# A change to a kernel

A Trainium2 kernel in raw Bass. Each change is traced through the code before it is run; then its result is given, and at the end why.

## The inputs

From the reference program:

~~~python
D_MODEL = 1024
BATCH = 1
SEQ = 2048
DEPTH = 1
D_MIX = D_MODEL
D_ATTN = D_MIX // 2
D_POOL = D_MIX - D_ATTN
HEAD_DIM = 64
N_Q_HEADS = D_ATTN // HEAD_DIM
N_KV_HEADS = 2
Q_PER_KV = N_Q_HEADS // N_KV_HEADS
D_KV = N_KV_HEADS * HEAD_DIM
WINDOW = 128
BLOCK = 128
N_BUCKETS = 32
MAX_DISTANCE = 128
POOL_WINDOWS = (2, 4, 8, 16)
N_POOL_GROUPS = len(POOL_WINDOWS)
POOL_GROUP = D_POOL // N_POOL_GROUPS
D_IN = 2 * D_ATTN + 2 * D_KV + 2 * D_POOL
EPS = 1e-6
NEG = -1e30
D_A = D_MODEL
D_B = D_MODEL
D_MIX_2 = D_A + D_B
N_GROUPS_A = 8
N_HEADS_B = 8
HEAD_DIM_B = D_B // N_HEADS_B
CHUNK = 128
SHORT_CONV = 3
FILTER_EMB = 33
FILTER_HIDDEN = 64
DECAY_TARGET = 1e-2
FAST_DECAY_PCT = 0.3
SLOW_DECAY_PCT = 1.5
D_IN_2 = 4 * D_A + 3 * D_B
_drawn_inputs = setup_inputs
def setup_inputs(seed=0):
    out = dict(first_inputs(seed))
    for name, value in second_inputs(seed + 1).items():
        if name != "x":
            out[name + "_2"] = value
    return out
def setup_inputs(seed=0):
    import zlib
    import numpy as np
    out = dict(_drawn_inputs(seed))
    spreads = {}
    factors = {'attn_sink': 8.0,
     'conv_b_2': 200.0,
     'filt_w1_2': 179.26,
     'filt_b1_2': 200.0,
     'filt_freq1_2': 200.0,
     'filt_w2_2': 168.854,
     'filt_b2_2': 200.0,
     'filt_freq2_2': 200.0,
     'filt_w3_2': 164.152,
     'filt_b3_2': 200.0,
     'filt_freq3_2': 200.0,
     'filt_w_out_2': 157.571,
     'sgu_norm_w_2': 11.095,
     'sgu_norm_b_2': 27.904,
     'sgu_b_2': 5.165,
     'conv_w_2': 2.972,
     'hyena_skip_2': 3.103}
    for name, (base, spread) in spreads.items():
        noise = np.random.default_rng([zlib.crc32(name.encode()), seed]).standard_normal(out[name].shape)
        drawn = base * np.exp(spread * noise) if base else spread * noise
        out[name] = __import__('jax').numpy.asarray(drawn.astype(out[name].dtype))
    for name, factor in factors.items():
        out[name] = (out[name] * factor).astype(out[name].dtype)
    return out
~~~

## The kernel

This version passes the check below. Parts that the changes do not touch are left out, as marked.

~~~python
import math
from contextlib import ExitStack
import concourse.bass as bass
import numpy as np
from concourse import mybir
F32 = mybir.dt.float32
F32R = mybir.dt.float32r
ALU = mybir.AluOpType
ACT = mybir.ActivationFunctionType
AX_X = mybir.AxisListType.X
P = 128
D = 1024
S = 2048
# ... lines 14 to 828 left out
CH = 256
NCH = D // CH
# ... lines 831 to 1628 left out
def long_convolution(nc, A, CC, HP, KX, M, PS, kept, L, gx_d, u_d, ya_d, yb_d):
    with ExitStack() as ctx:
# ... lines 1631 to 1658 left out
        LAST = 2 * NCH - 1
# ... lines 1660 to 1677 left out
        def lag_of(cc):
            return 2 if cc == NCH - 1 else 1
# ... lines 1680 to 1700 left out
        au_done = sem("au_done")
        ut_done = sem("ut_done")
# ... lines 1703 to 1721 left out
        def _(sp):
# ... lines 1723 to 1739 left out
            def gate_half(n):
                ug, half = n // 2, n % 2
                if ug == LAST:
                    sp.wait_ge(kgen_done, 16 * NCH)
# ... lines 1744 to 1758 left out
            for cc in range(NCH):
# ... lines 1760 to 1762 left out
                if cc + 1 < NCH:
                    if cc + 2 < NCH:
# ... lines 1765 to 1792 left out
            sp.wait_ge(ya_stored[0], 16 * NCH)
        @block.gpsimd
        def _(g):
            for kq in range(16, 16 * NCH):
# ... lines 1797 to 1799 left out
        def _(s):
# ... lines 1801 to 1844 left out
            inputs_out(1)
            for cc in range(NCH):
                for p in range(16):
                    n = 16 * cc + p
                    bank, ks = banks_of(n)[0], KS[:, p % 3]
                    s.wait_ge(kf_done, n + 1)
                    if n >= 3:
                        s.wait_ge(pm_done, n - 2)
                    for to in range(2):
                        s.activation(ks[HID * to:HID * to + HID, 0], PS[0:HID, bank, :], ACT.Copy).then_inc(ks_done, 1)
                    for to in range(2):
                        s.activation(ks[HID * to:HID * to + HID, 1], PS[HID:P, bank, :], ACT.Copy,
                                     scale=1.0 - 2.0 * to).then_inc(ks_done, 1)
                    if p == 0:
                        s.wait_ge(ks_done, ks_count(n) - 1)
                        s.activation(ks[0:1, 1, 0:CH], PS[HID:HID + 1, bank, 0:CH], ACT.Copy, scale=-1.0).then_inc(ks_done, 1)
                    if p >= lag_of(cc):
                        inverse_out(n - lag_of(cc))
                    if p:
                        if cc + 1 < NCH:
                            absolute(n + 15)
                        elif p in (12, 13):
                            s.wait_ge(au_done, 64)
                            features_high(s, kept, L, p - 12, 1)
                if cc + 1 == NCH:
                    s.wait_ge(uf_done, 64)
                    inverse_out(16 * cc + 14)
                    weights_high(s, kept, L, 0)
                    weights_high(s, kept, L, 1)
                    inverse_out(16 * cc + 15)
                    s.wait_ge(pm_done, 64)
                    weights_high(s, kept, L, 2)
                    skip(2 * cc)
                    weights_high(s, kept, L, 3)
                    skip(2 * cc + 1)
                    for n in range(4, W_EARLY):
                        weights_high(s, kept, L, n)
                    continue
                absolute(16 * cc + 31)
                for n in range(16 * cc + 16 - lag_of(cc), 16 * cc + 16):
                    inverse_out(n)
                skip(2 * cc)
                inputs_out(2 * cc + 2)
                inputs_out(2 * cc + 3)
                skip(2 * cc + 1)
        @block.vector
        def _(v):
            v.memset(ONES, 1.0).then_inc(ones_set, 1)
            def weighted(kq):
                cc, j = kq // 16, kq % 16
                v.wait_ge(kgen_done, kq + 1)
                if cc:
                    v.wait_ge(decay_in[kq % 4], 16 * ((kq - 16) // 4 + 1))
                else:
                    v.wait_ge(decay_done, 2 * kq + 2)
                if j == 0 and cc >= 2:
                    v.wait_ge(ia_done, 8 * (cc - 1))
                out = KB[cc % 2][:, 512 * j:512 * j + 512]
                v.tensor_tensor(out.rearrange("p (c x) -> p x c", x=2), PS[:, sample_bank(kq), :].rearrange("p (x c) -> p x c", x=2),
                                DEC[kq % 4].rearrange("p (x c) -> p x c", x=2), ALU.mult).then_inc(k_weighted, 1)
            def summed(kq):
                cc, j = kq // 16, kq % 16
                if j:
                    v.wait_ge(kabs_done, kq + 1)
                    if j > 1:
                        v.wait_ge(kabs_added, 15 * cc + j - 1)
                    v.tensor_tensor(KSUM, KSUM, KABS[j % 2], ALU.add).then_inc(kabs_added, 1)
            def filter_turned(cc, groups):
                for g in groups:
                    n = 16 * cc + g
                    if g == 0:
                        v.wait_ge(kabs_done, 16 * cc + 16)
                    v.wait_ge(ak_done, n + 1)
                    v.transpose(KTC[cc % 2][:, 16 * g:16 * g + 16], PS[:, n % 4, :]).then_inc(kt_done, 1)
            def inputs_turned(ug):
                ct = ug % 2
                for g in range(4):
                    n = 4 * ug + g
                    v.wait_ge(au_done, 2 * n + 2)
                    if g == 0 and ct == 0 and ug:
# ... lines 1925 to 1934 stand in the diff
                v.wait_ge(l1_done, cc + 1)
                for ct in range(2):
                    v.tensor_scalar(RL[:, cc % 2, ct:ct + 1], PS[:, 6 + ct, 0:1], 1e-6, None, ALU.add).then_inc(l1_read, 1)
                v.wait_ge(l1_read, 2 * cc + 2)
                v.reciprocal(RL[:, cc % 2], RL[:, cc % 2]).then_inc(rl_done, 1)
            def gate(ug):
                cc = ug // 2
                v.wait_ge(rl_done, cc + 1)
                v.wait_ge(skipped, ug + 1)
                gu = gated(ug).rearrange("p (m i) -> p i m", i=32)
                for q in range(4):
                    v.wait_ge(ia_done, 4 * ug + q + 1)
                    v.scalar_tensor_tensor(out=gu[:, 8 * q:8 * q + 8], in0=PS[:, 4 + q, :].rearrange("p (i m) -> p i m", m=64),
                                           scalar=RL[:, cc % 2, ug % 2:ug % 2 + 1], in1=gu[:, 8 * q:8 * q + 8],
                                           op0=ALU.mult, op1=ALU.add).then_inc(yc_done, 1)
            def gate_product(ug):
                v.wait_ge(yc_done, 4 * ug + 4)
                for half in range(2):
                    if ug == LAST:
                        v.wait_ge(gx_last_in, 32)
                    else:
                        v.wait_ge(gx_in[half], 16 * (ug + 1))
                    part = gated(ug)[:, 1024 * half:1024 * half + 1024]
                    ins = v.tensor_tensor(part, part, gate_part(2 * ug + half), ALU.mult).then_inc(gx_used, 1)
                v.wait_ge(gx_used, 2 * ug + 2)
                v.sem_inc(ya_done, 1)
            for kq in range(16):
                weighted(kq)
                if kq > 1:
                    summed(kq - 2)
            filter_turned(0, range(0, 1))
            summed(14)
            filter_turned(0, range(1, 2))
            summed(15)
            filter_turned(0, range(2, 16))
            norm(0)
            inputs_turned(0)
            inputs_turned(1)
            for cc in range(NCH):
                for p in range(16):
                    n = 16 * cc + p
                    u, ks = PS[:, banks_of(n)[1], :], KS[:, p % 3]
                    v.wait_ge(uf_done, n + 1)
                    v.wait_ge(ks_done, ks_count(n))
                    if n:
                        v.wait_ge(y_done, n)
                    v.tensor_tensor(PM[:, 0], u, ks[:, 0], ALU.mult)
                    v.tensor_tensor(PM[0:HID, 1], u[HID:P], ks[0:HID, 1], ALU.mult)
                    v.tensor_tensor(PM[HID:P, 1], u[0:HID], ks[HID:P, 1], ALU.mult).then_inc(pm_done, 1)
                    v.wait_ge(pm_done, n + 1)
                    v.tensor_tensor(UTB[:, p], PM[:, 0].rearrange("p (y c) -> p y c", y=2),
                                    PM[:, 1].rearrange("p (y c) -> p y c", y=2), ALU.subtract).then_inc(y_done, 1)
                    if cc + 1 < NCH:
                        weighted(n + 16)
                        if p >= 2:
                            summed(n + 14)
                    elif p in (13, 14):
                        features_low(v, kept, L, p - 13, 1)
                if cc + 1 == NCH:
                    weights_low(v, kept, L, 0)
                    weights_low(v, kept, L, 1)
                    outputs_turned(2 * cc)
                    weights_low(v, kept, L, 2)
                    outputs_turned(2 * cc + 1)
                    weights_low(v, kept, L, 3)
                    gate(2 * cc)
                    gate_product(2 * cc)
                    gate(2 * cc + 1)
                    gate_product(2 * cc + 1)
                    for n in range(4, W_EARLY):
                        weights_low(v, kept, L, n)
                    continue
                if cc + 1 < NCH:
                    filter_turned(cc + 1, range(0, 1))
# ... lines 2009 to 2018 stand in the diff
                if cc + 1 < NCH:
                    inputs_turned(2 * cc + 2)
                gate_product(2 * cc)
                if cc + 1 < NCH:
                    inputs_turned(2 * cc + 3)
                gate(2 * cc + 1)
                gate_product(2 * cc + 1)
        @block.tensor
        def _(t):
            h3 = H3.rearrange("p (m i) -> p i m", i=32)
            u16 = UIN.rearrange("p (k i) -> p i k", i=16)
            def generate(kq):
                cc, j = kq // 16, kq % 16
                if j == 0:
                    if cc:
                        t.wait_ge(chunk_in[cc % 2], 32 * ((cc + 1) // 2))
                    else:
                        t.wait_ge(kept.first_in, 64)
                if kq >= 16:
                    t.wait_ge(k_weighted, kq)
                elif kq >= 2:
                    t.wait_ge(k_weighted, kq - 1)
                if j == 0 and cc >= 2:
                    t.wait_ge(yc_done, 8 * (cc - 1))
                if j == 0 and cc:
                    t.wait_ge(l1_read, 2 * cc)
                for x in range(2):
                    for d in range(2):
                        p = slice(HID * d, HID * d + HID)
                        ins = t.matmul(PS[p, sample_bank(kq), CH * x:CH * x + CH], h3[p, 2 * j + x], WOC[cc % 2][p],
                                       start=True, stop=True)
                ins.then_inc(kgen_done, 1)
            def filter_first(cc):
                t.wait_ge(k_weighted, 16 * cc + 16)
                if cc:
                    t.wait_ge(pm_done, 16 * cc)
                for g in range(16):
                    n = 16 * cc + g
                    if g >= 4:
                        t.wait_ge(kt_done, n - 3)
                    t.matmul(PS[:, n % 4, :], AF, KTC[cc % 2][:, 16 * g:16 * g + 16], start=True, stop=True).then_inc(ak_done, 1)
                ksum = KSUM.rearrange("p (c x) -> p x c", x=2)
                t.wait_ge(kabs_added, 15 * cc + 15)
                if cc:
                    t.wait_ge(z_done, 16 * cc)
                if not cc:
                    t.wait_ge(ones_set, 1)
                for x in range(2):
                    for ct in range(2):
                        ins = t.matmul(PS[:, 6 + ct, 0:1], ksum[:, x, P * ct:P * ct + P], ONES, start=(x == 0), stop=(x == 1))
                ins.then_inc(l1_done, 1)
            def inputs_turn(ug):
                t.wait_ge(uin_in, 16 * (ug + 1))
# ... lines 2072 to 2078 stand in the diff
                        t.wait_ge(ui_done, n - 1)
                    for r in range(4):
                        ins = t.transpose(PS[:, q % 2, P * r:P * r + P], u16[:, 4 * q + r], IDENT)
                    ins.then_inc(utr_done, 1)
            def inputs_first(ug):
                t.wait_ge(ui_done, 4 * ug + 4)
                for g in range(4):
                    n = 4 * ug + g
                    if g >= 2:
                        t.wait_ge(ut_done, n - 1)
                    for x in range(2):
                        t.matmul(PS[:, 2 * (g % 2) + x, :], AFU[:, x], UIC[:, 32 * g:32 * g + 32],
                                 start=True, stop=True).then_inc(au_done, 1)
            def inverse(n):
                bp = n % 16
                t.wait_ge(y_done, n + 1)
                if n:
                    t.wait_ge(z_done, n)
                if bp == 0:
                    t.wait_ge(l1_read, n // 8 + 2)
                    if n:
                        t.wait_ge(yc_done, n // 2)
                for x in range(2):
                    ins = t.matmul(PS[:, 6, CH * x:CH * x + CH], INV[:, 2 * bp + x], UTB[:, bp, x],
                                   start=True, stop=True)
                ins.then_inc(inv_done, 1)
            def second_stage(cc):
                t.wait_ge(kt_done, 16 * cc + 16)
                t.wait_ge(ut_done, 8 * cc + 8)
                def forms(p):
                    n = 16 * cc + p
                    if p >= 3:
                        t.wait_ge(pm_done, n - 2)
                    if p == 2 and cc:
                        t.wait_ge(yc_done, 8 * cc)
                    for src, bank, formed in ((KTB[cc % 2], banks_of(n)[0], kf_done), (UTB, banks_of(n)[1], uf_done)):
                        for x in range(2):
                            ins = t.matmul(PS[:, bank, CH * x:CH * x + CH], STRIP[:, 2 * p + x], src[:, p, x], start=True, stop=True)
                        ins.then_inc(formed, 1)
                forms(0)
                for p in range(16):
                    n = 16 * cc + p
                    if p + 1 < 16:
                        forms(p + 1)
                    if p >= lag_of(cc):
                        inverse(n - lag_of(cc))
                    if cc + 1 < NCH:
                        generate(n + 16)
                for n in range(16 * cc + 16 - lag_of(cc), 16 * cc + 16):
                    inverse(n)
            def inverse_first(ug):
                cc, ct = ug // 2, ug % 2
                t.wait_ge(it_done, 2 * ug + 2)
                t.wait_ge(z_done, 16 * cc + 16)
                t.wait_ge(l1_read, 2 * cc + (4 if cc + 1 < NCH else 2))
                it = KTB[cc % 2]
                for q in range(4):
                    if ct:
                        t.wait_ge(yc_done, 4 * ug - 3 + q)
                    for x in range(8):
                        i = 8 * q + x
                        ins = t.matmul(PS[:, 4 + q, HID * x:HID * x + HID], it[:, i // 2, i % 2, P * ct:P * ct + P], AI,
                                       start=True, stop=True)
                    ins.then_inc(ia_done, 1)
            for kq in range(16):
                generate(kq)
            t.wait_ge(const2_in, 16 * 5)
            filter_first(0)
            inputs_turn(0)
            inputs_first(0)
            inputs_turn(1)
            inputs_first(1)
            t.wait_ge(fc_in, 16)
            for cc in range(NCH):
                second_stage(cc)
                if cc + 1 == NCH:
                    t.wait_ge(pm_done, 64)
                    first_products(t, kept, L, PS, 0)
                    first_products(t, kept, L, PS, 1)
                    inverse_first(2 * cc)
                    first_products(t, kept, L, PS, 2)
                    inverse_first(2 * cc + 1)
                    for n in range(3, W_EARLY - 1):
                        first_products(t, kept, L, PS, n)
                    continue
                if cc + 1 < NCH:
                    filter_first(cc + 1)
                    inputs_turn(2 * cc + 2)
                inverse_first(2 * cc)
                if cc + 1 < NCH:
                    inputs_first(2 * cc + 2)
                    inputs_turn(2 * cc + 3)
                inverse_first(2 * cc + 1)
                if cc + 1 < NCH:
# ... lines 2173 to 2226 left out
def output(nc, A, HP, PS, kept, L, x1_d, ya_d, yb_d, out, o_stored):
    with ExitStack() as ctx:
# ... lines 2229 to 2247 left out
        def _(sp):
# ... lines 2249 to 2251 left out
            for b in range(2):
                sp.wait_ge(kept.ya_stored[b], 16 * NCH)
# ... lines 2254 to 2345 left out
        PS = ctx.enter_context(nc.psum_tensor("PS", [P, 8, 512], F32))
# ... lines 2347 to 2436 left out
def constants():
# ... lines 2438 to 2458 left out
    later = c["c_delta"].reshape(NCH, 1, 1, 1, CH)[1:]
# ... lines 2460 to 2489 left out
~~~

## The check

Each version is built for the chip and then run in the instruction-level simulator with its race detector on. The run must end, and the outputs must be finite and agree with the reference within bounds. A version can fail by a data race, a semaphore race, a deadlock, NaN or inf, wrong values, a read of memory that it has not written, or a refusal by the build. The simulator fills memory that was never written with NaN and refuses most reads of bytes that still belong to an earlier tile.

## Change 1, to the kernel above

~~~diff
--- before.py
+++ after.py
@@ -1925,10 +1925,10 @@
                         v.wait_ge(it_done, 2 * ug)
                     v.transpose(UTC[:, P * ct + 32 * g:P * ct + 32 * g + 32],
                                 PS[:, 2 * (g % 2):2 * (g % 2) + 2, :].rearrange("p x (c i) -> p c x i", i=16)).then_inc(ut_done, 1)
-            def outputs_turned(ug):
+            def outputs_turned(ug, halves=(0, 1)):
                 cc, ct = ug // 2, ug % 2
                 v.wait_ge(z_done, 16 * cc + 16)
-                for h in range(2):
+                for h in halves:
                     c = P * ct + 64 * h
                     v.transpose(KTC[cc % 2][:, c:c + 64], UTC[:, c:c + 64]).then_inc(it_done, 1)
             def norm(cc):
@@ -2009,10 +2009,11 @@
                     summed(16 * cc + 30)
                     filter_turned(cc + 1, range(1, 2))
                     summed(16 * cc + 31)
-                    filter_turned(cc + 1, range(2, 8))
-                outputs_turned(2 * cc)
-                if cc + 1 < NCH:
-                    filter_turned(cc + 1, range(8, 16))
+                    filter_turned(cc + 1, range(2, 6))
+                    outputs_turned(2 * cc, (0,))
+                    filter_turned(cc + 1, range(6, 11))
+                    outputs_turned(2 * cc, (1,))
+                    filter_turned(cc + 1, range(11, 16))
                     norm(cc + 1)
                 outputs_turned(2 * cc + 1)
                 gate(2 * cc)
@@ -2072,7 +2073,7 @@
                 if ug % 2 == 0:
                     t.wait_ge(kt_done, 8 * ug + 16)
                 else:
-                    t.wait_ge(ut_done, 4 * ug)
+                    t.wait_ge(ut_done, 4 * ug - 1)
                 for q in range(4):
                     n = 4 * ug + q
                     if q >= 2:
~~~

### Trace

1. The diff, hunk by hunk.
 - `outputs_turned(ug, halves=(0, 1))`: VectorE; reads `UTC`, writes `KTC[cc % 2]`, waits on `z_done`, increments `it_done` once per half.
 - VectorE main loop: `filter_turned(cc + 1, ...)` ranges become 2-6, 6-11 and 11-16, with the halves of `outputs_turned(2 * cc)` between them. `KTC`, `kt_done`, `it_done`; PSUM banks 0-3 through `PS[:, n % 4, :]`.
 - `inputs_turn`, odd `ug`: TensorE waits for `ut_done` at `4 * ug - 1` instead of `4 * ug`. It concerns PSUM banks 0-3.

2. Halves and counts. For ug = 0, half 0 covers columns 0-63 and half 1 covers columns 64-127, the same union as before. `it_done` still gains 2 per ug. `inverse_first(ug)` waits for `2 * ug + 2`, so for ug = 0 it needs both halves. `inputs_turned(2)` waits for `2 * ug` = 4, which is met by `outputs_turned(0)` and `outputs_turned(1)`, both earlier on VectorE. Both calls repeat `v.wait_ge(z_done, 16 * cc + 16)`, so the reads of `UTC` keep their wait. The one-element tuples `(0,)` and `(1,)` iterate properly.

3. Coverage of groups. The calls are 0, 1, 2-5, 6-10 and 11-15, making 16 transposes, so `kt_done` reaches 16(cc+1)+16. Dropping the inner `if cc + 1 < NCH` changes nothing, because the last trip leaves by `continue` and calls `outputs_turned(2 * cc)` with the default halves.

4. Can the new VectorE order deadlock? Half 0 now precedes groups 6 and 7. It needs `z_done` 16cc+16, which comes from the last `inverse_out(n)` on ScalarE. The matching `inverse(n)` calls end `second_stage(cc)` on TensorE, ahead of `filter_first(cc + 1)`. ScalarE issues `absolute(16 * cc + 31)` first, and the `summed` calls for it stand before half 0 on VectorE. No printed dependency leads back to groups 6 or 7. Half 1 comes later than before, but `inverse_first(2 * cc)` stands after `filter_first(cc + 1)` and `inputs_turn(2 * cc + 2)`, the latter needing all 16 groups anyway. No cycle appears.

5. Do the halves collide with the filter groups? With cc = 0, half 0 writes `KTC[0]` while `filter_turned(1, ...)` and `filter_first(1)` use `KTC[1]`. With cc = 1 the roles swap. `z_done` 16cc+16 follows the last inversion of chunk cc, which follows its last `forms`, so the TensorE reads of `KTB[cc % 2]` are over. The halves touch no PSUM. This hunk closes on the `cc % 2` index and the `z_done` wait.

6. The lowered wait, at the place where it stands. `inputs_turned(ug)` increments `ut_done` once per g and reads `PS[:, 2 * (g % 2):2 * (g % 2) + 2, :]`: g = 0 and 2 read banks 0,1; g = 1 and 3 read banks 2,3. For ug = 1 the new wait is 3, so g = 0, 1, 2 of ug 0 are finished and g = 3 may still be reading banks 2,3. `inputs_turn(1)` writes `PS[:, q % 2, ...]`, banks 0,1 only. Those writes are safe, because the last reader of banks 0,1 was g = 2. VectorE is strict FIFO, so count 3 identifies those three.

7. What else did count 4 protect? The next user of banks 2,3 on TensorE is `inputs_first(1)`: `t.matmul(PS[:, 2 * (g % 2) + x, :], ...)`. Its waits are:
 - `t.wait_ge(ui_done, 4 * ug + 4)` = 8 at the start.
 - g = 0, n = 4: no `ut_done` wait; writes banks 0,1.
 - g = 1, n = 5: no `ut_done` wait, since `if g >= 2` is false; writes banks 2,3.
 - g = 2, n = 6: `ut_done` at 5; g = 3, n = 7: `ut_done` at 6.
 The write at g = 1 needs VectorE's read for n = 3 to be finished, that is `ut_done` at 4. The old wait in `inputs_turn(1)` gave exactly that. The first later wait reaching 4 is at g = 2, after the write.

8. Does another chain order n = 3's transpose before g = 1's matmul? `ui_done` 8 is ScalarE's evacuation of the four groups of ug 1. TensorE produces those with `utr_done`, after `ut_done` 3 only. The inner wait `ui_done` at n - 1 adds only ScalarE progress. The body of `inputs_out` is left out; nothing printed has it wait on `ut_done`, and its evident work, emptying banks 0,1, needs nothing from VectorE's read of banks 2,3. The matmuls for n = 3 raise `au_done`, which lets VectorE start its read, not prove it ended. TensorE's own order does not cover a VectorE read.

9. The first trip: cc = 0, ug = 3. TensorE runs `inputs_first(2)`, `inputs_turn(3)` (new wait 11), `inverse_first(1)`, `inputs_first(3)`. Does `inverse_first(1)` restore the order? Its waits are `it_done` 4, `z_done` 16, `l1_read` 4 and `yc_done` 4*1-3+q, at most 4. `yc_done` 4 comes from `gate(0)`, which VectorE issues before `inputs_turned(2)`. `it_done` and `l1_read` also come from earlier VectorE work. None covers the transpose for n = 11 reading banks 2,3, so `inputs_first(3)` at g = 1 writes them unordered. The last trip, cc = 2 with ug = 7, has the same shape: wait 27, with 28 needed.

10. Even ug for contrast. `inputs_turn(2)` waits for `kt_done` 32, whose last increment is a VectorE transpose issued after all of `inputs_turned(1)`, so VectorE's in-order completion covers it. Only odd ug lost its cover.

11. Nature of the hazard. A TensorE write and a VectorE read touch the same bytes of banks 2,3 with no semaphore between them. The Trainium skill's PSUM page says engines must be kept apart per bank and quadrant by semaphores, and that a TensorE write meeting a VectorE read there is a collision. In practice four rounds of transposes and evacuations separate the two, so values may well come out right, but time does not replace an ordering edge for a race detector.

12. Weighing. The halves and regrouping appear sound, with no deadlock or lost count. The `4 * ug - 1` wait is safe for banks 0,1 but removes the only printed guard of banks 2,3 before `inputs_first(ug)` g = 1, first at ug = 1 in the prologue. The forecast is a data race there; the remaining doubt is an unseen ScalarE wait, or a detector that judges by actual overlap.

Verdict before the run: it fails with a data race (chance of passing: 17 in 100).

### Result

The version failed with a data race.

~~~text
PsumBankConflict: PSUM bank conflict (core 0): PE WRITE(PS) and the earlier DVE READ(PS) both use PSUM bank 2, partitions 0-31, and nothing orders them: the earlier instruction is DVE instruction #2228 and engine PE is only synchronized with DVE instructions through #2227.
Prior Instruction I-17581 : DVE StreamTranspose wait:S[au_done]>=8 out=[dt.float32@M3_set+25792:[[42252, 128], [2, 32], [512, 16], [1, 2]]] in=[dt.float32@PS_set+1024:[[4096, 128], [16, 32], [512, 2], [1, 16]]]  update:S[ut_done]++1
Current Instruction I-18894 :  PE Matmult out=[dt.float32@PS_set+1024:[[4096, 128], [1, 512]]] in=[dt.float32@M3_set+35904:[[42252, 128], [2, 32], [256, 8], [1, 2]], dt.float32@M3_set+41216:[[42252, 128], [1, 128]]] start_tensor_calc=True stop_tensor_calc=True tile_size=(128, 128) tile_position=(0, 0)  update:S[au_done]++1
~~~

## Trying a fix

Steps 7 and 8 found it: DVE #2228 is the n = 3 transpose, begun at `au_done` 8, reading bank 2; the PE write is `inputs_first(1)` at g = 1. PE is synchronized only through #2227, the third `ut_done` increment. That write needs `ut_done` at `4 * ug`, likewise for every later odd ug.

~~~diff
--- before.py
+++ after.py
@@ -2086,5 +2086,5 @@
                 for g in range(4):
                     n = 4 * ug + g
-                    if g >= 2:
+                    if g >= 2 or (g == 1 and ug):
                         t.wait_ge(ut_done, n - 1)
                     for x in range(2):
~~~

At g = 1, `n - 1` equals `4 * ug`, so banks 2,3 are written only after the previous ug's last transpose, while `inputs_turn` keeps its earlier start. Those transposes precede on VectorE and need nothing from this matmul, so no deadlock appears. Even ug gains only a wait that `kt_done` already covers. Some risk remains that the first message hid a fault in the reordered halves or in the left-out `inputs_out`. Chance of passing: 91 in 100.

The patched version passed the check.

The passing run confirms that the new wait orders the pair and that no further fault shows. The patched version was not run on a chip. The patch cures the fault: the write now awaits its real reader. Even ug above 0 waits too, for order already held through `kt_done`. The earlier start of `inputs_turn` stays. The regrouped halves passed only together with it; no run tested them alone.

## Why change 1 failed

The rule that decides the case is that a count in a semaphore wait guards every later access of the same engine that has no sufficient wait of its own, but only against the work that the count proves finished. It comes from the code and the message. Before the change, `ut_done` at `4 * ug` in `inputs_turn` protected banks 2 and 3 as well. The Trainium skill's PSUM page makes it a chip rule too: a TensorE write meeting a VectorE read in one bank and quadrant raises `PSUM_COLLISION`. A chip is therefore exposed, though the intervening work may keep the two apart in time; not run.

The trace in hindsight. The forecast was right, and step 7 decided it. The result settles both doubts of step 12: no unseen ScalarE wait ordered this pair, and the checker asks for an ordering edge. Step 8 rested on the omitted body of `inputs_out`. Step 9 placed `inputs_first(3)` after `inverse_first(1)`, where the lines are left out, and step 5 assumed that `KTB` and `KTC` share storage. Step 9 also calls cc = 2 the last trip; `NCH` is 4, so cc = 3 is the last, and cc = 2 is only the last trip that turns inputs. The later odd ug of step 9 were not reached by the failing run. The halves and regrouped ranges stand unchanged in the patched version, which bears out steps 2 to 5 in the simulator.

To carry over. When a wait on a shared counter is lowered because the next accesses touch only part of what it protected, here some PSUM banks, check the later accesses on that engine to the rest, and find which of them has no sufficient wait of its own and so relied on the old count.
